# A change to a kernel

A Trainium2 kernel in raw Bass. Each change is traced through the code before it is run; then its result is given, and at the end why.

## The inputs

From the reference program:

~~~python
D_MODEL = 1024
BATCH = 1
SEQ = 512
DEPTH = 2
N_MIXERS = 2
N_POOL_GROUPS = 4
POOL_GROUP = D_MODEL // N_POOL_GROUPS
POOL_WINDOWS = (2, 4, 8, 16)
N_HEADS = 16
QK_NOPE = 64
QK_ROPE = 32
V_HEAD = 64
Q_LORA = D_MODEL // 4
KV_LORA = D_MODEL // 8
ROPE_THETA = 10000.0
D_FF = 11 * D_MODEL // 4
Q_BLOCK = 128
EPS = 1e-6
N_MOD = 9
N_POOL_LAYERS = (DEPTH + 1) // 2
N_MLA_LAYERS = DEPTH // 2
ATTN_SCALE = (QK_NOPE + QK_ROPE) ** -0.5
HEAD_DIM = 64
SB_HEADS = 8
SB_WIDTH = SB_HEADS * HEAD_DIM
NSA_HEADS = 8
NSA_KV_HEADS = 2
NSA_GROUP = NSA_HEADS // NSA_KV_HEADS
NSA_WIDTH = NSA_HEADS * HEAD_DIM
NSA_KV_WIDTH = NSA_KV_HEADS * HEAD_DIM
NSA_BRANCHES = 3
CMP_LEN = 32
CMP_STRIDE = 16
CMP_HIDDEN = 256
SEL_BLOCK = 64
SEL_TOP_N = 8
WINDOW = 512
NORM_EPS = 1e-6
FORCED_BONUS = 1e4
NEG_INF = -1e30
N_IN = 4 * SB_WIDTH + NSA_WIDTH + 6 * NSA_KV_WIDTH + NSA_BRANCHES * NSA_HEADS + NSA_WIDTH + 2 * D_MODEL
_drawn_inputs = setup_inputs
def setup_inputs(seed=0):
    out = dict(first_inputs(seed))
    for name, value in second_inputs(seed + 1).items():
        if name != "x":
            out[name + "_2"] = value
    return out
def setup_inputs(seed=0):
    import zlib
    import numpy as np
    out = dict(_drawn_inputs(seed))
    spreads = {}
    factors = {'pool_b': 3.956,
     'mla_q_norm': 6.183,
     'norm_g_2': 8.0,
     'q_norm_g_2': 8.0,
     'k_norm_g_2': 8.0,
     'cmp_pe_2': 8.0,
     'cmp_b1_2': 8.0}
    for name, (base, spread) in spreads.items():
        noise = np.random.default_rng([zlib.crc32(name.encode()), seed]).standard_normal(out[name].shape)
        drawn = base * np.exp(spread * noise) if base else spread * noise
        out[name] = __import__('jax').numpy.asarray(drawn.astype(out[name].dtype))
    for name, factor in factors.items():
        out[name] = (out[name] * factor).astype(out[name].dtype)
    return out
~~~

## The kernel

This version passes the check below. Parts that the changes do not touch are left out, as marked.

~~~python
from contextlib import ExitStack
import numpy as np
import concourse.bass as bass
from concourse import mybir
ALU = mybir.AluOpType
ACT = mybir.ActivationFunctionType
AXX = mybir.AxisListType.X
F32 = mybir.dt.float32
F32R = mybir.dt.float32r
I32 = mybir.dt.int32
P = 128
D = 1024
S = 512
# ... lines 14 to 28 left out
        self.sem, self.values, self.planned, self.given = sem, {}, 0, 0
# ... lines 30 to 37 left out
    def at(self, label):
        return self.values[label]
    def give(self, instruction, label):
        self.given += 1
        assert self.values[label] == self.given, (label, self.values[label], self.given)
        instruction.then_inc(self.sem, 1)
# ... lines 44 to 46 left out
class Chain:
    def __init__(self, engine, sem):
        self.engine, self.sem, self.n = engine, sem, 0
    def link(self, instruction):
        instruction.then_inc(self.sem, 1)
        self.n += 1
    def sync(self):
        self.engine.wait_ge(self.sem, self.n)
    def step(self, instruction):
        self.link(instruction)
        self.sync()
class Columns:
    def __init__(self):
        self.at, self.n = {}, 0
    def add(self, name, n):
        self.at[name] = self.n
# ... lines 63 to 73 left out
def kernel_program(nc, stream, ada, xT, params, consts, constsr, pool_band, mla_rope, rope_cst,
                   pos, w2, held, out, NU):
    col = param_columns()
    with ExitStack() as ctx:
        top = [(nc.sbuf_base + 63) // 64 * 64]
        def at(name, shape, dt=F32):
            size = 4 * int(np.prod(shape[1:]))
            made = nc.alloc_sbuf_tensor_at(name, shape, dt, offset=top[0])
            top[0] += (size + 31) // 32 * 32
            return made
        x_base = top[0]
        X = at("X", [P, NC, S])
        keys_hi = nc.alloc_sbuf_tensor_at("keys_hi", [P, 2, 2, S], F32R, offset=x_base)
        keys_lo = nc.alloc_sbuf_tensor_at("keys_lo", [P, 2, 2, S], F32R, offset=x_base + 16 * S)
# ... lines 88 to 92 left out
        std_base = top[0]
# ... lines 94 to 96 left out
        ta_base = top[0]
# ... lines 98 to 115 left out
        top[0] = h_base
        y_ffn = at("y_ffn", [P, NC, S])
        top[0] = h_base
        pt2_hi = at("pt2_hi", [P, 2, 4, S], F32R)
        pt2_lo = at("pt2_lo", [P, 2, 4, S], F32R)
        top[0] = region
        a_hi = at("a_hi", [P, NF, S], F32R)
        a_lo = at("a_lo", [P, NF, S], F32R)
        ada_first = nc.alloc_sbuf_tensor_at("ada_first", [P, 2 * NC, D], F32, offset=region)
        ada_raw = at("ada_raw", [P, 2, D])
        ada_acc = at("ada_acc", [P, D])
        top[0] = region
# ... lines 128 to 144 left out
        stage_loaded = sem("stage_loaded")
# ... lines 146 to 149 left out
        act_own, dve_own = sem("act_own"), sem("dve_own")
        prod = Signal(sem("products"))
# ... lines 152 to 165 left out
        part_hi = Signal(sem("part_hi"))
# ... lines 167 to 169 left out
        def bank(g):
            return psum[:, g % 4]
# ... lines 172 to 229 left out
        def plan_pool(L):
# ... lines 231 to 235 left out
            for pair in range(2):
# ... lines 237 to 256 left out
        def split_lo(dve, u, early=False):
# ... lines 258 to 260 left out
            dve.tensor_tensor(w_lo[:, u % RING], raw[:, u % RAW], w_hi[:, u % RING].bitcast(F32),
                              ALU.subtract).then_inc(lo_ready, 1)
# ... lines 263 to 266 left out
        def split_lo_loop(dve, i, per, u):
# ... lines 268 to 270 left out
            dve.tensor_tensor(w_lo[:, u % RING], raw[:, u % RAW], w_hi[:, u % RING].bitcast(F32),
                              ALU.subtract).then_inc(lo_ready, 1)
        def low_gpsimd(pool, u, i=None):
            pool.wait_ge(hi_ready, u + 1 if i is None else i * RING + (u + 1))
            pool.tensor_tensor(w_lo[:, u % RING], raw[:, u % RAW], w_hi[:, u % RING].bitcast(F32),
                               ALU.subtract).then_inc(lo_ready, 1)
# ... lines 277 to 285 left out
        def three_passes(pe, dst, weights, moving, first=True, last=True, skip=False):
            n, total = 0, 3 * len(weights)
            for wi, mi in ((0, 0), (1, 0), (0, 1)):
                for w, m in zip(weights, moving):
                    mm = pe.matmul(dst, w[wi], m[mi], start=(first and n == 0),
# ... lines 291 to 297 left out
        def chunks_of(hi, lo, ks):
            return [(hi[:, k], lo[:, k]) for k in ks]
        def free_bank(pe, g):
            pe.wait_ge(evac.sem, evac.at(("g", g - 4)))
        def dense_first(pe, L, u, g, units, lag=4):
# ... lines 303 to 346 left out
        def full_act(act, L, sources):
            for c, (src, wait) in enumerate(sources):
# ... lines 349 to 366 left out
        def pre_act(act, L, shift=None, between=None):
# ... lines 368 to 381 left out
        def low_dve(dve, L, c, shift):
            dve.wait_ge(part_hi.sem, part_hi.at((L, c)))
            if shift is None:
                op = dve.tensor_tensor(h_lo[:, c], tb[:, c % 2], h_hi[:, c].bitcast(F32), ALU.subtract)
            else:
                op = dve.scalar_tensor_tensor(out=h_lo[:, c], in0=tb[:, c % 2], scalar=mod[:, shift, c:c + 1],
                                              in1=h_hi[:, c].bitcast(F32), op0=ALU.add, op1=ALU.subtract)
            h_ready.give(op, (L, c))
        def column_dve(dve, own_order, to, gains, index, weight=1.0):
# ... lines 391 to 395 left out
        def pre_dve(dve, L, columns, shift=None):
# ... lines 397 to 402 left out
        def post_chunk_act(act, L, n, g, y, scale=1.0 / 32, bias=0.0):
# ... lines 404 to 419 left out
        def post_chunk_dve(dve, own_order, L, n, g, y):
# ... lines 421 to 437 left out
            else:
                own_order.step(product)
                added = dve.tensor_tensor(rstd[:], rstd[:], tb[:, 1], ALU.add)
                if L != "pool" and n < NC - 1:
                    own_order.link(added)
                    dve.wait_ge(sq_ready.sem, sq_ready.at(F) + 2 * n + 2)
                    own_order.link(dve.tensor_tensor(std[:], std[:], sq[:, 0], ALU.add))
# ... lines 445 to 492 left out
        def post_dve(dve, own_order, L, y, after, columns, shift, ahead):
# ... lines 494 to 508 left out
            def move(c):
                own_order.link(dve.tensor_tensor(ta[:, c % 2], y[:, c], psum[:, 6], ALU.mult))
# ... lines 511 to 639 left out
        def ffn_act(act, L, shift, segments):
# ... lines 641 to 648 left out
            def pair(i, q):
# ... lines 650 to 663 left out
            for q in range(2):
                pair(None, q)
            b = 2
            for times, j in segments:
                with act.Fori(0, times) as i:
                    for q in range(4):
                        pair(i, b + q)
# ... lines 671 to 682 left out
        def ffn_dve(dve, own_order, L, gains, mods, segments, j2):
# ... lines 684 to 691 left out
            def pair(i, q, j, rows):
# ... lines 693 to 707 left out
                f = slice(q, q + 1) if i is None else bass.ds(i * 4 + q, 1)
                dve.tensor_tensor(a_lo[:, f, :].rearrange("p a n -> p (a n)"), tb[:, s],
                                  a_hi[:, f, :].bitcast(F32).rearrange("p a n -> p (a n)"),
                                  ALU.subtract).then_inc(evac.sem, 1)
            for q in range(2):
                pair(None, q, None, ())
            b = 2
            for times, j in segments:
                with dve.Fori(0, times) as i:
                    for q in range(4):
                        pair(i, b + q, j, ADA_ROWS[q])
# ... lines 719 to 734 left out
        def pool_pe(pe, L):
            u, g = own[L, "u"], own[L, "g"]
            for group in range(4):
                pair, half = divmod(group, 2)
                s = (u + pair) % RING
                pe.wait_ge(lo_ready, u + pair + 1)
# ... lines 741 to 743 left out
                for t in range(4):
                    tok = slice(t * P, (t + 1) * P)
                    if half == 0:
                        free_bank(pe, g + 4 * pair + t)
                    mm = three_passes(pe, bank(g + 4 * pair + t)[:, 256 * half:256 * half + 256],
                                      [(h_hi[:, 2 * group + k, tok], h_lo[:, 2 * group + k, tok]) for k in range(2)],
                                      ws, first=(half == 0), last=(half == 1), skip=True)
                    if half == 1:
                        prod.give(mm, ("u", u + pair) if t == 3 else ("g", g + 4 * pair + t))
            g += 8
            pe.wait_ge(h_ready.sem, h_ready.at((L, "band")))
            for c in range(NC):
# ... lines 756 to 759 left out
                feat = slice(c * P, (c + 1) * P)
                for t in range(4):
# ... lines 762 to 769 left out
                    if t in (0, 3):
                        edge = slice(0, EDGE) if t == 0 else slice(S - EDGE, S)
# ... lines 772 to 776 left out
        def pool_act(act, L, before):
# ... lines 778 to 784 left out
            for n in range(8):
                if n == 4:
                    split_hi(act, u + 3)
                pair, t = divmod(n, 4)
                evac_split_act(act, g + n, z_hi[:, t, 512 * pair:512 * pair + 512])
# ... lines 790 to 794 left out
        def pool_dve(dve, own_order, L):
            b, scale = col.at["pool_b"], col.at["pool_scale"]
            post_columns(dve, own_order, L)
            own_order.link(dve.tensor_tensor(pool_col[:, 0], bcol[:], par[:, scale:scale + NC], ALU.mult))
# ... lines 799 to 801 left out
            edges = (slice(EDGE, 2 * EDGE), slice(P, P + EDGE))
            own_order.link(dve.tensor_tensor(band_lo[:, 0], band[:, 0, :, edges[0]],
                                             band_hi[:, 0, :, edges[0]].bitcast(F32), ALU.subtract))
            h_ready.give(dve.tensor_tensor(band_lo[:, 1], band[:, 2, :, edges[1]],
                                           band_hi[:, 2, :, edges[1]].bitcast(F32), ALU.subtract), (L, "band"))
            u, g = own[L, "u"], own[L, "g"]
            split_lo(dve, u + 2)
            for n in range(8):
                if n == 4:
                    split_lo(dve, u + 3)
                pair, t = divmod(n, 4)
                cols = slice(512 * pair, 512 * pair + 512)
# ... lines 814 to 857 left out
        def values_pe(pe, L, A, t, passes):
# ... lines 859 to 864 left out
            for n_pass in passes:
                wi, mi = ((0, 0), (1, 0), (0, 1))[n_pass]
                for j in range(n):
                    q, count = A["start"](t, j), n * n_pass + j
                    mm = pe.matmul(dst[:, q:S], A["values"](t, j)[wi],
                                   A["moving"](mi, t, P, j), start=(first and count == 0),
# ... lines 871 to 873 left out
        def softmax_act(act, L, A, extra):
            last = 4 * A["tasks"]
            def hi(k):
# ... lines 877 to 886 left out
            for k in range(last):
# ... lines 888 to 896 left out
                if k:
                    hi(k - 1)
                extra(act, "act", k, 1)
            hi(last - 1)
            extra(act, "act", last)
        def softmax_dve(dve, order, L, A, extra):
# ... lines 903 to 922 left out
            def lo(k):
# ... lines 924 to 927 left out
                turned_lo.give(dve.tensor_tensor(
                    A["place"](1, t, rows, n, i), psum[0:rows, 6 + k % 2, 0:n * P].rearrange("p (a n) -> p a n", n=P),
                    A["place"](0, t, rows, n, i).bitcast(F32), ALU.subtract), (L, k))
            extra(dve, "dve", -1)
            maximum(0)
            for k in range(last):
# ... lines 934 to 936 left out
                if k:
                    lo(k - 1)
                extra(dve, "dve", k, 1)
            lo(last - 1)
# ... lines 941 to 948 left out
        def evac_split_act(act, g, hi, factor=1.0):
            act.wait_ge(prod.sem, prod.at(("g", g)))
            evac_hi.give(act.activation(hi, bank(g), ACT.Copy, scale=factor), g)
        def evac_split_dve(dve, g, hi, lo, factor=1.0):
            dve.wait_ge(evac_hi.sem, evac_hi.at(g))
            evac.give(dve.scalar_tensor_tensor(out=lo, in0=bank(g), scalar=factor, in1=hi.bitcast(F32),
                                               op0=ALU.mult, op1=ALU.subtract), ("g", g))
        top[0] = region
# ... lines 957 to 971 left out
        top[0] = on_base
# ... lines 973 to 975 left out
        top[0] = sq_base
        kv_hi = at("kv_hi", [P, S], F32R)
        kv_lo = at("kv_lo", [P, S], F32R)
        top[0] = mla_end
# ... lines 980 to 1064 left out
        def mla_scores(pe, t, i, dst):
            q, ev = slice(i * P, (i + 1) * P), own["mla", "events"]
# ... lines 1067 to 1090 left out
        def mla_extra(L):
            def product(pe, kind, p):
# ... lines 1093 to 1100 left out
                else:
                    for j in range(4):
                        tok = slice(j * P, (j + 1) * P)
# ... lines 1104 to 1106 left out
            def heads(kind, p):
                hi, lo = (qt_hi, qt_lo) if kind == "q" else (kt_hi, kt_lo)
                return [(slice(64 * side, 64 * side + 64), (2 * p + side) % 4, hi, lo) for side in range(2)]
            def values_view(g):
                return bank(g).rearrange("p (a b n) -> p a b n", a=4, b=2)
            def high(act, kind, p):
# ... lines 1113 to 1127 left out
                else:
                    act.wait_ge(prod.sem, prod.at(("g", g)))
                    for side, (rows, slot, hi, _) in enumerate(heads(kind, p)):
                        op = act.activation(hi[rows, slot], bank(g)[rows], ACT.Copy,
                                            scale=ATTN_SCALE if kind == "q" else 1.0)
                    evac_hi.give(op, g)
            def low(dve, kind, p):
# ... lines 1135 to 1139 left out
                if kind == "v":
                    op = dve.tensor_tensor(vt_lo[:, p % 2, :, 0:3:2, :], values_view(g),
                                           vt_hi[:, p % 2, :, 0:3:2, :].bitcast(F32), ALU.subtract)
                else:
                    for rows, slot, hi, lo in heads(kind, p):
                        op = dve.scalar_tensor_tensor(out=lo[rows, slot], in0=bank(g)[rows],
                                                      scalar=ATTN_SCALE if kind == "q" else 1.0,
                                                      in1=hi[rows, slot].bitcast(F32), op0=ALU.mult,
                                                      op1=ALU.subtract)
# ... lines 1149 to 1221 left out
        def split_value_act(act, label, src, hi, factor=1.0):
            act.wait_ge(scaled.sem, scaled.at(label))
            part_hi.give(act.activation(hi, src, ACT.Copy, scale=factor), label)
        def split_value_dve(dve, label, src, hi, lo):
            dve.wait_ge(part_hi.sem, part_hi.at(label))
            h_ready.give(dve.tensor_tensor(lo, src, hi.bitcast(F32), ALU.subtract), label)
        def mla_act(act, order, L):
            u, g = own[L, "u"], own[L, "g"]
            def zeros(c):
                tile = (qt_hi, qt_lo, kt_hi, kt_lo)[c // 2]
                rows, first = ((slice(96, 128), 0), (slice(0, 32), 1))[c % 2]
# ... lines 1233 to 1252 left out
            for rows, first in ((slice(64, 96), 0), (slice(32, 64), 1)):
# ... lines 1254 to 1276 left out
        def mla_dve(dve, order, L):
# ... lines 1278 to 1299 left out
            dve.wait_ge(part_hi.sem, part_hi.at((L, "rot", "k")))
            for rows, first in ((slice(64, 96), 0), (slice(32, 64), 1)):
                op = dve.tensor_tensor(kt_lo[rows, first:4:2], tb[rows, 1:2].broadcast_to((32, 2, S)),
                                       kt_hi[rows, first:4:2].bitcast(F32), ALU.subtract)
            h_ready.give(op, (L, "rot", "k"))
            u, g = u + 4, g + 4
            for r in range(4):
                dve.wait_ge(prod.sem, prod.at(("g", g + r)))
                evac.give(dve.tensor_scalar(rotary(r), bank(g + r), ATTN_SCALE, None, ALU.mult), ("g", g + r))
            def by_cosine(r):
                dve.wait_ge(evac.sem, evac.at(("g", g + r)))
                dve.wait_ge(h_ready.sem, h_ready.at((L, "rot", r - 2 if r >= 2 else "k")))
                order.link(dve.tensor_tensor(tb[:, r % 2], rotary(r), mrope[:, 0], ALU.mult))
            def by_sine(r):
                dve.wait_ge(sums.sem, sums.at((L, "rot", r)))
                order.step(dve.tensor_tensor((std, rstd)[r % 2][:], psum[:, ROTARY_BANKS[r % 2]], mrope[:, 1],
                                             ALU.mult))
                scaled.give(dve.tensor_tensor(tb[:, r % 2], tb[:, r % 2], (std, rstd)[r % 2][:], ALU.add),
                            (L, "rot", r))
            for first in (0, 2):
                by_cosine(first)
                by_cosine(first + 1)
                by_sine(first)
                by_sine(first + 1)
                for r in (first, first + 1):
                    split_value_dve(dve, (L, "rot", r), tb[:, r % 2], qr_hi[:, r], qr_lo[:, r])
            dve.wait_ge(part_hi.sem, part_hi.at((L, "zeros")))
            softmax_dve(dve, order, L, mla_attention, mla_extra(L))
            u, g = own[L, "wo"], own[L, "wog"]
            split_lo(dve, u)
            split_lo(dve, u + 1)
            out_dve(dve, order, L, u, g, y_ffn)
            follow(dve, order, L, y_ffn)
        def out_dve(dve, order, L, u, g, y):
            post_columns(dve, order, L)
            for n in range(NC):
                split_lo(dve, u + n + LEAD)
                post_chunk_dve(dve, order, L, n, g, y)
        TAB = S + 32
        top[0] = region
        ya_hi = at("ya_hi", [P, 4, S], F32R)
        ya_lo = at("ya_lo", [P, 4, S], F32R)
# ... lines 1342 to 1357 stand in the diff
        top[0] = hybrid
        cload = at("cload", [P, NCONSTR, P])
        top[0] = hybrid
        nq_hi = at("nq_hi", [P, 4, S], F32R)
        q_lo_base = top[0]
        nq_lo = at("nq_lo", [P, 4, S], F32R)
        after_q = top[0]
        rotated_k = at("rotated_k", [P, 2, S])
        kc_hi = at("kc_hi", [P, 2, 32], F32R)
        kc_lo = at("kc_lo", [P, 2, 32], F32R)
        top[0] += 4 * (2 * S - 4 * 32)
        nv_hi = at("nv_hi", [P, 4, 2, 3, 64], F32R)
        nv_lo = at("nv_lo", [P, 4, 2, 3, 64], F32R)
        zb_base = top[0]
        zb = at("zb", [P, 4, S])
        rope_base = top[0]
        rcos = at("rcos", [P, TAB])
        rsin = at("rsin", [P, TAB])
        f_hi = at("f_hi", [P, 992], F32R)
        f_lo_base = top[0]
        f_lo = at("f_lo", [P, 992], F32R)
        hid = at("hid", [P, 2, 62])
        w2s = at("w2s", [P, 2, 256])
        kc_base = top[0]
        vc_hi = at("vc_hi", [P, 3, 64], F32R)
        vc_lo = at("vc_lo", [P, 3, 64], F32R)
        rc = at("rc", [P, 6])
        halves = at("halves", [P, 24])
        pn_base = top[0]
        pn = at("pn", [P, 2, S])
        pt_base = top[0]
        def shared(name, tile, shape, dt=F32):
            return nc.alloc_sbuf_tensor_at(name, shape, dt, offset=tile)
        rotated_q = shared("rotated_q", q_lo_base, [P, 4, S])
        f_sum = [shared("f_sum0", f_lo_base, [P, 992]), shared("f_sum1", pn_base, [P, 992])]
        f1_hi = shared("f1_hi", ta_base, [P, 992], F32R)
        f1_lo = shared("f1_lo", pn_base, [P, 992], F32R)
        inv_hi = shared("inv_hi", std_base, [P, S], F32R)
        inv_lo = shared("inv_lo", rstd_base, [P, S], F32R)
        pick = shared("pick", zb_base + 4 * S, [P, 12 * 64], F32R)
        nf = at("nf", [P, 6, S])
        zk = at("zk", [P, 2, 2, S // 2])
        top[0] = pt_base
# ... lines 1401 to 1403 left out
        ma_first = nc.alloc_sbuf_tensor_at("ma_first", [P, 4, S], F32, offset=ta_base)
        gate_b = nc.alloc_sbuf_tensor_at("gate_b", [P, NC, S], F32, offset=region)
        top[0] = rope_base
        pt1.append([at("pt1b_hi", [P, 13, P], F32R), at("pt1b_lo", [P, 13, P], F32R)])
        assert top[0] <= kc_base
        top[0] = mod_base
# ... lines 1410 to 1412 left out
        top[0] = pt_base
# ... lines 1414 to 1416 left out
        top[0] = after_q
        mg_hi = at("mg_hi", [P, NC, S], F32R)
        mg_lo_two = at("mg_lo_two", [P, 2, S], F32R)
        mg_lo_six = nc.alloc_sbuf_tensor_at("mg_lo_six", [P, 6, S], F32R, offset=rope_base)
# ... lines 1421 to 1425 left out
        weights_lo = Signal(sem("sb_weights_split"))
# ... lines 1427 to 1430 left out
        for pair in range(4):
            MERGE += [("ga", 2 * pair, 3 * pair), ("ga", 2 * pair + 1, 3 * pair + 1),
                      ("a", 2 * pair, 3 * pair + 2), ("a", 2 * pair + 1, 3 * pair + 2)]
# ... lines 1434 to 1452 left out
        def plan_hybrid(l):
# ... lines 1454 to 1463 left out
            if l == 0:
                part_hi.plan("crr")
# ... lines 1466 to 1483 left out
            for k in range(16):
                for signal in (zs, logs, softplus, exponent, weights, weights_lo):
                    signal.plan((L, k))
            for h in range(8):
                if h % 2 == 0:
                    prod.plan(("sb", L, h))
                else:
                    prod.plan(("g", cur.g))
                    prod.values["sb", L, h] = prod.planned
# ... lines 1493 to 1587 left out
                part_hi.plan((L, "mg", n))
                h_ready.plan((L, "mg", n))
            own[L, "ud"], own[L, "gd"] = cur.u, cur.g
            for n in range(NC):
                plan_unit(cur.g)
                evac.plan(("g", group()))
            own[L, "after"] = cur.g - NC
        def stream_ready(before, c):
            if isinstance(before, tuple):
                return evac.sem, evac.at(("g", own[before, "after"] + c))
            return x_ready.sem, x_ready.at((before, c))
        def natural_pe(pe, u, g, per_unit, width, units_of, between=None):
            for m in range(units_of):
                if m and between is not None:
                    between(m)
                pe.wait_ge(lo_ready, u + m + 1)
                s = (u + m) % RING
                ks = range(per_unit * m, min(per_unit * (m + 1), NC))
                for t in range(4):
                    tok = slice(t * P, (t + 1) * P)
                    if m == 0:
                        free_bank(pe, g + t)
                    mm = three_passes(
                        pe, bank(g + t)[:, 0:width], [(h_hi[:, k, tok], h_lo[:, k, tok]) for k in ks],
                        [(w_hi[:, s, (k - ks[0]) * width:(k - ks[0] + 1) * width],
                          w_lo[:, s, (k - ks[0]) * width:(k - ks[0] + 1) * width]) for k in ks],
                        first=(m == 0), last=(m == units_of - 1))
                    if m == units_of - 1 and t < 3:
                        prod.give(mm, ("g", g + t))
                prod.give(mm, ("u", u + m))
        def sb_blocks(L, m):
            h, e = divmod(m, 2)
            if e == 0:
                return [(3, slice(3 * P, S), 4 + h % 2, 0), (2, slice(2 * P, S), 4 + h % 2, P)]
            g = own[L, "sbg", 0] + h // 2 + (2 if h % 2 else 0)
            return [(1, slice(P, S), 6 + h % 2, 0), (0, slice(0, S), g % 4, 0)]
        def sb_spans(L, m):
            blocks_of = sb_blocks(L, m)
            if m % 2 == 0:
                return [(psum[:, blocks_of[0][2], 0:3 * P], slice(0, 3 * P))]
            return [(psum[:, b, 0:S - j * P], slice(SB_AT[j], SB_AT[j] + S - j * P)) for j, _, b, _ in blocks_of]
# ... lines 1629 to 1636 stand in the diff
                    return
                h = m // 2
                if m >= 4:
                    pe.wait_ge(weights.sem, weights.at((L, m - 4)))
                if m % 4 == 3 and h // 2 >= 2:
                    pe.wait_ge(evac.sem, evac.at(("g", own[L, "sbg", h // 2 - 2])))
                k_hi, k_lo = sb_keys(h // 2)
                for j, q, b, at_ in sb_blocks(L, m):
                    keys = slice(j * P, (j + 1) * P)
                    three_passes(pe, psum[:, b, at_:at_ + S - j * P],
                                 [(k_hi[:, h % 2, keys], k_lo[:, h % 2, keys])],
                                 [(ya_hi[:, h // 2, q], ya_lo[:, h // 2, q])],
                                 first=(at_ == 0), last=False, skip=True)
                    mm = pe.matmul(psum[:, b, at_:at_ + P], crr[:, R_IDENT], crr[:, R_STRICT_T], start=False,
                                   stop=True, skip_group_check=True)
                zs.give(mm, (L, m))
            def accumulate(m):
                pe.wait_ge(softplus.sem, softplus.at((L, m)))
                for j, q, b, at_ in sb_blocks(L, m):
                    for jj in range(j, 4):
                        dst = psum[:, b, at_ + (jj - j) * P:at_ + S - j * P]
                        for part in (sp_hi, sp_lo):
                            mm = pe.matmul(dst, crr[:, R_NEGTRI if jj == j else R_NEGONES],
                                           part[:, m // 2 % 2, SB_AT[jj]:SB_AT[jj] + S - jj * P],
                                           start=False, stop=True, skip_group_check=True)
                exponent.give(mm, (L, m))
            def values(h):
                g = own[L, "sbg", h // 2]
                pe.wait_ge(weights_lo.sem, weights_lo.at((L, 2 * h + 1)))
                if h % 2 == 0:
                    free_bank(pe, g)
                n = 0
# ... lines 1669 to 1675 stand in the diff
                prod.give(mm, ("sb", L, h))
            z(0)
# ... lines 1678 to 1686 stand in the diff
                if m < 16:
                    act.wait_ge(zs.sem, zs.at((L, m)))
                    if m >= 2:
                        act.wait_ge(softplus.sem, softplus.at((L, m - 2)))
                    for src, to in sb_spans(L, m):
                        order.link(act.activation(sb_t[:, to], src, ACT.Abs))
                    order.sync()
                    order.link(act.activation(sb_t[:, sb_all(m)], sb_t[:, sb_all(m)], ACT.Exp, scale=-1.0))
            def logarithms(m):
                if m < 16:
                    order.sync()
                    logs.give(act.activation(sb_t[:, sb_all(m)], sb_t[:, sb_all(m)], ACT.Ln, bias=1.0), (L, m))
            def weigh(m):
                act.wait_ge(exponent.sem, exponent.at((L, m)))
                if m >= 2:
                    act.wait_ge(weights_lo.sem, weights_lo.at((L, m - 2)))
                spans = sb_spans(L, m)
                for n, (src, to) in enumerate(spans):
                    op = act.activation(sb_w[:, to], src, ACT.Exp)
                    if n + 1 < len(spans):
                        order.link(op)
                    else:
                        weights.give(op, (L, m))
            act.preload_act_table_set("natural_log_exp_and_others")
            exps(0)
# ... lines 1712 to 1723 stand in the diff
            part_hi.give(act.activation(ya_hi[:, p], rstd[:], ACT.Copy), (L, "ya", p))
        def sb_dve(dve, order, L):
            def softpluses(m):
                dve.wait_ge(logs.sem, logs.at((L, m)))
                if m >= 4:
                    dve.wait_ge(exponent.sem, exponent.at((L, m // 2 * 2 - 3)))
                for src, to in sb_spans(L, m):
                    order.link(dve.scalar_tensor_tensor(out=sb_t[:, to], in0=src, scalar=0.0,
                                                        in1=sb_t[:, to], op0=ALU.max, op1=ALU.add))
                order.sync()
                t, hi, lo = sb_t[:, sb_all(m)], sp_hi[:, m // 2 % 2, sb_all(m)], sp_lo[:, m // 2 % 2, sb_all(m)]
# ... lines 1735 to 1746 stand in the diff
                    dve.wait_ge(prod.sem, prod.at(("g", g)))
                    if p:
                        dve.wait_ge(h_ready.sem, h_ready.at((L, "ya", p - 1)))
                    dve.wait_ge(value.sem, value.at((L, "za", p)))
                    evac.give(dve.tensor_tensor(rstd[:], bank(g), za[:, p], ALU.mult), ("g", g))
                else:
                    dve.wait_ge(part_hi.sem, part_hi.at((L, "ya", p)))
                    h_ready.give(dve.tensor_tensor(ya_lo[:, p], rstd[:], ya_hi[:, p].bitcast(F32),
# ... lines 1755 to 1767 stand in the diff
                return t // 6, t % 6 // 3, t % 3
            def run(pe, t, i, dst):
                c, side, b = parts(t)
                if t == 2 and i == 0:
                    pe.wait_ge(h_ready.sem, h_ready.at((L, "rot", 6)))
                    pe.wait_ge(evac.sem, evac.at(("g", own[L, "gb"] + G_W[1])))
                q = slice(i * P, (i + 1) * P)
                w = (i + 1) * P if b < 2 else 32
                moving = ((keys_hi[:, side, b, 0:w], keys_lo[:, side, b, 0:w]) if b < 2 else
                          (kc_hi[:, side], kc_lo[:, side]))
                three_passes(pe, dst, [(nq_hi[:, c, q], nq_lo[:, c, q])], [moving], last=False,
                             skip=True)
                if b < 2:
                    return pe.matmul(dst[:, i * P:(i + 1) * P], crr[:, R_IDENT], crr[:, R_CAUSAL],
                                     start=False, stop=True, skip_group_check=True)
                return pe.matmul(dst, crr[:, R_IDENT], crr[:, R_NEG31, 32 * i:32 * i + 32],
                                 start=False, stop=True, skip_group_check=True)
            def values(t, j):
                c, side, b = parts(t)
                pick = ((lambda v: v[:, j, b, side:side + 2, :]) if b < 2 else
                        (lambda v: v[:, side:side + 2, :]))
                pair = (nv_hi, nv_lo) if b < 2 else (vc_hi, vc_lo)
                return tuple(pick(v).rearrange("p a n -> p (a n)") for v in pair)
            def free(pe, g, t):
                if t >= 12:
                    pe.wait_ge(evac.sem, evac.at(("g", own[L, "ng", t // 6 - 2])))
            def gate(t, i):
                c, side, b = parts(t)
                g = 8 * (1, 2, 0)[b] + 4 * side + c
                return gt[:, i, g:g + 1]
            return {
                "tasks": 24, "width": lambda t, i: (i + 1) * P if t % 3 < 2 else 32, "scores": run,
                "gate": gate, "parts": {1: (0,), 2: (1,), 3: (2,)}, "p": pn, "slots": 2,
                "place": lambda m, t, rows, n, i: pt1[t % 2][m][0:rows, i:i + 3 * n - 2:3, :],
                "moving": lambda m, t, rows, j: pt1[t % 2][m][0:rows, 4 * j:3 * j + 4, :]
                .rearrange("p a n -> p (a n)"),
                "rows": lambda t: P if t % 3 < 2 else 32, "blocks": lambda t: 4 if t % 3 < 2 else 1,
                "start": lambda t, j: j * P, "values": values, "ident": ident[:],
                "group": lambda t: (own[L, "ng", t // 6], t % 6 == 0, t % 6 == 5, sparse_out(t // 6)),
                "free": free,
                "bank7": (L, "n", 6),
# ... lines 1809 to 1817 left out
        def merge_pe(pe, L, k):
            for x in range(MERGE_STEP * k, MERGE_STEP * (k + 1)):
# ... lines 1820 to 1825 left out
                (wi, mi), c = ((0, 0), (1, 0), (0, 1))[n // per], n % per
                weight = unit_blocks(u, [c if kind != "a" else 4 * (i % 2) + c])[0][wi]
                moving = ((ya_hi, ya_lo) if kind == "a" else (h_hi, h_lo))[mi][:, c]
# ... lines 1829 to 1858 left out
        def nsa_extra(L):
            def run(eng, who, k, phase=0):
# ... lines 1861 to 1887 left out
                for s in steps:
# ... lines 1889 to 1894 left out
                    else:
                        eng.wait_ge(part_hi.sem, part_hi.at((L, "yb", c)))
                        h_ready.give(eng.tensor_tensor(nq_lo[:, c], rstd[:], nq_hi[:, c].bitcast(F32),
                                                       ALU.subtract), (L, "yb", c))
# ... lines 1899 to 1927 left out
        def item_sine_dve(dve, order, L, n):
# ... lines 1929 to 1931 left out
            order.link(dve.tensor_tensor(item(n)[1], item(n)[1], tb[:, n % 2], ALU.add))
# ... lines 1933 to 1939 left out
        def inverses_dve(dve, L):
# ... lines 1941 to 1943 left out
            h_ready.give(dve.tensor_tensor(inv_lo[0:2 * ITEMS], rstd[0:2 * ITEMS],
                                           inv_hi[0:2 * ITEMS].bitcast(F32), ALU.subtract), (L, "inv"))
# ... lines 1946 to 1955 left out
        SIDES = ((slice(0, 64), 0), (slice(64, 128), 1))
        def item_hi_act(act, L, n):
# ... lines 1958 to 1961 left out
            for rows, side in SIDES:
                op = act.activation(keys_hi[rows, side, n - 4], rotated_k[rows, n - 4], ACT.Copy)
            part_hi.give(op, (L, "rot", n))
        def item_lo_dve(dve, order, L, n):
# ... lines 1966 to 1969 left out
            for rows, side in SIDES:
                op = dve.tensor_tensor(keys_lo[rows, side, n - 4], rotated_k[rows, n - 4],
                                       keys_hi[rows, side, n - 4].bitcast(F32), ALU.subtract)
            h_ready.give(op, (L, "rot", n))
        def key_zeros_dve(dve, order, l):
            dve.wait_ge(x_held, 16 * (l + 1))
            for rows, side in SIDES:
                for tile in (keys_hi, keys_lo):
                    order.link(dve.memset(tile[rows, 1 - side].bitcast(F32), 0.0))
        KEY = {"x": slice(0, 32), "turned": slice(32, 64), "scratch": slice(64, 96)}
# ... lines 1980 to 2012 left out
        def key_lo_dve(dve, L):
            dve.wait_ge(part_hi.sem, part_hi.at((L, "rot", 6)))
            for rows, side in SIDES:
                op = dve.tensor_tensor(kc_lo[rows, side], tb[rows, 1, KEY["turned"]], kc_hi[rows, side].bitcast(F32),
                                       ALU.subtract)
            h_ready.give(op, (L, "rot", 6))
        def hybrid_pe(pe, l):
# ... lines 2020 to 2031 left out
            if l == 0:
                pe.wait_ge(part_hi.sem, part_hi.at("crr"))
# ... lines 2034 to 2131 left out
        def hybrid_act(act, order, l, before):
# ... lines 2133 to 2142 left out
            if l == 0:
                for k, c in enumerate((ONES64, PERM64)):
                    act.dma_start(crf[:, k], consts[:, c * P:(c + 1) * P]).then_inc(stage_loaded, 16)
                act.dma_start(cload[:].rearrange("p a n -> p (a n)"), constsr).then_inc(stage_loaded, 16)
            if l == 0:
                act.wait_ge(stage_loaded, own[L, "loaded0"])
                part_hi.give(act.activation(crr[:], cload[:], ACT.Copy), "crr")
# ... lines 2150 to 2173 left out
            act.wait_ge(prod.sem, prod.at(("sb", L, 7)))
# ... lines 2175 to 2263 left out
            u = own[L, "ud"]
            preload(act, ACT.Sqrt)
            for n in range(NC):
                split_hi(act, u + n + LEAD)
        def tables_dve(dve, order, L):
            a, t = flat(ta, TAB), flat(pn, TAB)
            dve.wait_ge(stage_loaded, own[L, "loaded1"])
            order.step(dve.tensor_copy(a[:, 0:S], posi[:]))
            order.step(dve.tensor_reduce(t[:, 0:32], a[:, 0:S].rearrange("p (a b) -> p a b", b=16), AXX, ALU.add))
            order.link(dve.tensor_scalar(a[:, S + 31:S + 32], t[:, 31:32], 1.0 / 32, None, ALU.mult))
            order.step(dve.tensor_tensor(a[:, S:S + 31], t[:, 0:31], t[:, 1:32], ALU.add))
            order.step(dve.tensor_scalar(a[:, S:S + 31], a[:, S:S + 31], 1.0 / 32, None, ALU.mult))
            order.step(dve.tensor_scalar(a, a, rc[:, 0:1], None, ALU.mult))
            magic = 1.5 * 2 ** 23
            two_pi = 6.283185307179586
            c1 = 6.28125
            c2 = 2029.0 / 2 ** 20
            c3 = two_pi - c1 - c2
            for k in range(2):
                r = flat((tb, sq)[k], TAB)
                order.step(dve.tensor_scalar(t, a, 1 / two_pi, 0.25 * k, ALU.mult, ALU.add))
                order.step(dve.tensor_scalar(t, t, magic, None, ALU.add))
                order.step(dve.tensor_scalar(t, t, magic, None, ALU.subtract))
                order.step(dve.scalar_tensor_tensor(out=r, in0=t, scalar=-c1, in1=a, op0=ALU.mult, op1=ALU.add))
                order.step(dve.scalar_tensor_tensor(out=r, in0=t, scalar=-c2, in1=r, op0=ALU.mult, op1=ALU.add))
                order.step(dve.scalar_tensor_tensor(out=r, in0=t, scalar=-c3, in1=r, op0=ALU.mult, op1=ALU.add))
                if k:
                    order.step(dve.tensor_scalar(r, r, two_pi / 4, None, ALU.add))
                scaled.give(dve.tensor_scalar(r, r, 3.1415925, -3.1415925, ALU.min, ALU.max), (L, "angle", k))
            dve.wait_ge(value.sem, value.at((L, "trig", 1)))
            order.step(dve.tensor_scalar(rsin[:], rsin[:], rc[:, 1:2], None, ALU.mult))
        def hybrid_dve(dve, order, l):
            L = ("hy", l)
            attention = nsa_attention(l)
            ng = col.at["norm_g_2"] + 8 * l
            if l == 1:
                full_dve(dve, L)
                pre_dve(dve, L, par[:, ng:ng + 8])
            u, g = own[L, "ua"], own[L, "ga"]
            order.link(dve.memset(va_hi[:, :, :, 1, :].bitcast(F32), 0.0))
            order.step(dve.memset(va_lo[:, :, :, 1, :].bitcast(F32), 0.0))
            for c in range(8):
# ... lines 2306 to 2312 stand in the diff
                    dve.wait_ge(x_held, 16 * (l + 1))
                dve.wait_ge(evac_hi.sem, evac_hi.at(g + c))
                hi, lo = sb_keys(c - 4)
                for rows, side in SIDES:
                    op = dve.tensor_tensor(lo[rows, side], bank(g + c)[rows], hi[rows, side].bitcast(F32), ALU.subtract)
                evac.give(op, ("g", g + c))
            for m in range(4):
                split_lo(dve, u + 8 + m + LEAD)
            key_zeros_dve(dve, order, l)
            for t in range(4):
                dve.wait_ge(evac_hi.sem, evac_hi.at(g + 8 + t))
                evac.give(dve.tensor_tensor(
                    va_lo[:, t, :, 0:3:2, :], bank(g + 8 + t).rearrange("p (a b n) -> p a b n", a=4, b=2),
                    va_hi[:, t, :, 0:3:2, :].bitcast(F32), ALU.subtract), ("g", g + 8 + t))
            for c in range(4):
                split_lo(dve, u + 12 + c + LEAD)
                dve.wait_ge(prod.sem, prod.at(("g", g + 12 + c)))
                evac.give(dve.tensor_copy(za[:, c], bank(g + 12 + c)), ("g", g + 12 + c))
            sb_dve(dve, order, L)
            u, g = own[L, "ub"], own[L, "gb"]
            order.link(dve.memset(nv_hi[:, :, :, 1, :].bitcast(F32), 0.0))
            order.link(dve.memset(nv_lo[:, :, :, 1, :].bitcast(F32), 0.0))
            order.link(dve.memset(kcf[:], 0.0))
            order.link(dve.memset(vc_lo[:].bitcast(F32), 0.0))
            order.link(dve.memset(kc_hi[:].bitcast(F32), 0.0))
            order.link(dve.memset(kc_lo[:].bitcast(F32), 0.0))
            scaled.give(dve.memset(vc_hi[:].bitcast(F32), 0.0), (L, "vc"))
            order.step(dve.memset(halves[:], 0.0))
            order.link(dve.memset(halves[0:64, 10:11], 1.0))
            order.link(dve.memset(halves[64:128, 11:12], 1.0))
            c = col.at["q_norm_2"] + l
            order.link(dve.tensor_scalar(qgain[:], par[:, c:c + 1], 0.125, None, ALU.mult))
            order.sync()
            tables_dve(dve, order, L)
            for kv in range(2):
                dve.wait_ge(prod.sem, prod.at(("g", g + kv)))
                for side in range(2):
                    for odd in range(2):
                        op = dve.tensor_copy(zk[64 * odd:64 * odd + 64, kv, side],
                                             bank(g + kv)[64 * side:64 * side + 64, odd:S:2])
                        if side + odd < 2:
                            order.link(op)
                evac.give(op, ("g", g + kv))
            for kv in range(2):
                pe_col = col.at["cmp_pe"] + 32 * l + 16 * kv
                dve.wait_ge(evac.sem, evac.at(("g", g + kv)))
                for side in range(2):
                    for a in range(2):
# ... lines 2361 to 2367 left out
                        else:
                            order.link(op)
# ... lines 2370 to 2378 left out
            for t in range(4):
                dve.wait_ge(evac_hi.sem, evac_hi.at(g + G_N + t))
                order.link(dve.tensor_tensor(
                    nv_lo[:, t, :, 0:3:2, :],
                    bank(g + G_N + t)[:, 0:256].rearrange("p (a b n) -> p a b n", a=2, b=2),
                    nv_hi[:, t, :, 0:3:2, :].bitcast(F32), ALU.subtract))
# ... lines 2385 to 2401 left out
            for t in range(4):
                op = dve.tensor_scalar(gt[:, t, 0:8], gt[:, t, 0:8], rc[:, 2 + t:3 + t], None, ALU.mult)
                if t < 3:
                    order.link(op)
# ... lines 2406 to 2423 left out
            evac.give(dve.tensor_tensor(
                vc_lo[0:NCMP, 0:3:2, :], bank(g + G_W[1])[0:NCMP, 0:P].rearrange("p (a n) -> p a n", a=2),
                vc_hi[0:NCMP, 0:3:2, :].bitcast(F32), ALU.subtract), ("g", g + G_W[1]))
# ... lines 2427 to 2429 left out
            def merge_lo(n):
                dve.wait_ge(part_hi.sem, part_hi.at((L, "mg", n)))
                h_ready.give(dve.scalar_tensor_tensor(out=mg_lo(n), in0=sq[:, n % 2], scalar=0.5,
                                                      in1=mg_hi[:, n].bitcast(F32), op0=ALU.mult,
                                                      op1=ALU.subtract), (L, "mg", n))
# ... lines 2435 to 2573 left out
def hybrid_units(units, blocks, w_in, cmp_w1, w_up_a, w_up_b, w_out):
# ... lines 2575 to 2599 left out
    merge = np.concatenate([m for pair in pairs for m in pair] + [units(gate_b), units(b)])
# ... lines 2601 to 2606 left out
def constants():
# ... lines 2608 to 2627 left out
    for g, w in enumerate((2, 4, 8, 16)):
# ... lines 2629 to 2706 left out
~~~

## The check

Each version is built for the chip and then run in the instruction-level simulator with its race detector on. The run must end, and the outputs must be finite and agree with the reference within bounds. A version can fail by a data race, a semaphore race, a deadlock, NaN or inf, wrong values, a read of memory that it has not written, or a refusal by the build. The simulator fills memory that was never written with NaN and refuses most reads of bytes that still belong to an earlier tile.

## Change 1, to the kernel above

~~~diff
--- before.py
+++ after.py
@@ -1342,16 +1342,26 @@
         crr = at("crr", [P, NCONSTR, P], F32R)
         crf = at("crf", [P, 2, P])
         hybrid = top[0]
-        ka_hi = at("ka_hi", [P, 2, 2, S], F32R)
-        ka_lo = at("ka_lo", [P, 2, 2, S], F32R)
+        ka_base = top[0]
+        ka = at("ka", [P, 2, 2, 2, S], F32R)
         va_hi = at("va_hi", [P, 4, 4, 3, 64], F32R)
         va_lo = at("va_lo", [P, 4, 4, 3, 64], F32R)
         za = at("za", [P, 4, S])
         SB_AT, SB_ALL = {3: 0, 2: P, 1: 3 * P, 0: 6 * P}, 10 * P
         sp_hi = at("sp_hi", [P, 2, SB_ALL], F32R)
         sp_lo = at("sp_lo", [P, 2, SB_ALL], F32R)
-        wt_hi = at("wt_hi", [P, SB_ALL], F32R)
-        wt_lo = at("wt_lo", [P, SB_ALL], F32R)
+        WT_LAST = SB_AT[0]
+        wt_hi = [at("wt_hi0", [P, SB_ALL], F32R),
+                 nc.alloc_sbuf_tensor_at("wt_hi1", [P, SB_ALL], F32R, offset=ka_base)]
+        wt_lo0 = at("wt_lo0", [P, SB_ALL], F32R)
+        wt_lo1 = nc.alloc_sbuf_tensor_at("wt_lo1", [P, WT_LAST], F32R, offset=ka_base + 4 * SB_ALL)
+        wt_lo1_last = nc.alloc_sbuf_tensor_at("wt_lo1_last", [P, S], F32R, offset=std_base)
+        def weights_low(h, span):
+            if h % 2 == 0:
+                return wt_lo0[:, span]
+            if span.start >= WT_LAST:
+                return wt_lo1_last[:, span.start - WT_LAST:span.stop - WT_LAST]
+            return wt_lo1[:, span]
         sb_t = nc.alloc_sbuf_tensor_at("sb_t", [P, SB_ALL], F32, offset=ta_base)
         sb_w = nc.alloc_sbuf_tensor_at("sb_w", [P, SB_ALL], F32, offset=sq_base)
         assert top[0] <= nc.sbuf_usable_end, (top[0], nc.sbuf_usable_end)
@@ -1629,8 +1639,9 @@
         def sb_all(m):
             return slice(0, 3 * P) if m % 2 == 0 else slice(3 * P, SB_ALL)
         def sb_keys(pair):
-            hi, lo = (ka_hi, ka_lo) if pair < 2 else (keys_hi, keys_lo)
-            return hi[:, :, pair % 2], lo[:, :, pair % 2]
+            if pair < 2:
+                return ka[:, pair, 0], ka[:, pair, 1]
+            return keys_hi[:, :, pair % 2], keys_lo[:, :, pair % 2]
         def sb_pe(pe, L):
             def z(m):
                 if m >= 16:
@@ -1669,7 +1680,8 @@
                 for wi, mi in ((0, 0), (1, 0), (0, 1)):
                     for j in range(4):
                         v = (va_hi, va_lo)[wi][:, j, h // 2, h % 2:h % 2 + 2, :].rearrange("p a n -> p (a n)")
-                        mm = pe.matmul(bank(g)[:, j * P:S], v, (wt_hi, wt_lo)[mi][:, SB_AT[j]:SB_AT[j] + S - j * P],
+                        span = slice(SB_AT[j], SB_AT[j] + S - j * P)
+                        mm = pe.matmul(bank(g)[:, j * P:S], v, weights_low(h, span) if mi else wt_hi[h % 2][:, span],
                                        start=(n == 0 and h % 2 == 0), stop=(n == 11 and h % 2 == 1),
                                        skip_group_check=True)
                         n += 1
@@ -1678,9 +1690,9 @@
             z(1)
             for m in range(16):
                 z(m + 2)
+                accumulate(m)
                 if m % 2 == 1 and m >= 3:
                     values((m - 3) // 2)
-                accumulate(m)
             values(7)
         def sb_act(act, order, L):
             def exps(m):
@@ -1712,12 +1724,13 @@
             logarithms(0)
             for m in range(16):
                 exps(m + 1)
+                logarithms(m + 1)
                 if m:
                     weigh(m - 1)
-                logarithms(m + 1)
-                if m % 4 == 2 and m >= 6:
-                    sb_out_act(act, L, (m - 6) // 4)
+                if m % 4 == 0 and m >= 8:
+                    sb_out_act(act, L, (m - 8) // 4)
             weigh(15)
+            sb_out_act(act, L, 2)
             sb_out_act(act, L, 3)
         def sb_out_act(act, L, p):
             act.wait_ge(evac.sem, evac.at(("g", own[L, "sbg", p])))
@@ -1735,12 +1748,20 @@
                 order.step(dve.tensor_copy(hi, t))
                 softplus.give(dve.tensor_tensor(lo, t, hi.bitcast(F32), ALU.subtract), (L, m))
             def split_weights(m):
-                if m % 2 == 0 and m:
-                    dve.wait_ge(prod.sem, prod.at(("sb", L, m // 2 - 1)))
+                h = m // 2
+                if m % 2 == 0 and h >= 2:
+                    dve.wait_ge(prod.sem, prod.at(("sb", L, h - 2)))
                 dve.wait_ge(weights.sem, weights.at((L, m)))
-                w, hi, lo = sb_w[:, sb_all(m)], wt_hi[:, sb_all(m)], wt_lo[:, sb_all(m)]
-                order.step(dve.tensor_copy(hi, w))
-                weights_lo.give(dve.tensor_tensor(lo, w, hi.bitcast(F32), ALU.subtract), (L, m))
+                order.step(dve.tensor_copy(wt_hi[h % 2][:, sb_all(m)], sb_w[:, sb_all(m)]))
+                spans = [sb_all(m)]
+                if m % 4 == 3:
+                    spans = [slice(spans[0].start, WT_LAST), slice(WT_LAST, SB_ALL)]
+                for n, span in enumerate(spans):
+                    op = dve.tensor_tensor(weights_low(h, span), sb_w[:, span], wt_hi[h % 2][:, span].bitcast(F32),
+                                           ALU.subtract)
+                    if n + 1 < len(spans):
+                        order.link(op)
+                weights_lo.give(op, (L, m))
             def out(p, phase):
                 g = own[L, "sbg", p]
                 if phase == 0:
@@ -1755,13 +1776,15 @@
                                                    ALU.subtract), (L, "ya", p))
             for m in range(16):
                 softpluses(m)
-                if m:
-                    split_weights(m - 1)
-                if m % 4 in (2, 3) and m >= 6:
-                    out((m - 6) // 4, m % 4 - 2)
+                if m >= 2:
+                    split_weights(m - 2)
+                if m % 4 < 2 and m >= 8:
+                    out((m - 8) // 4, m % 4)
+            split_weights(14)
             split_weights(15)
-            out(3, 0)
-            out(3, 1)
+            for p in (2, 3):
+                out(p, 0)
+                out(p, 1)
         def nsa_attention(l):
             L = ("hy", l)
             def parts(t):
@@ -2306,7 +2329,7 @@
                 split_lo(dve, u + c + LEAD)
                 if c < 4:
                     rows, side = SIDES[c % 2]
-                    order.link(dve.memset((ka_hi, ka_lo)[c // 2][rows, 1 - side].bitcast(F32), 0.0))
+                    order.link(dve.memset(ka[rows, :, c // 2, 1 - side].bitcast(F32), 0.0))
                     evac_split_dve(dve, g + c, ya_hi[:, c], ya_lo[:, c], 0.125)
                     continue
                 if c == 6:
~~~

### Trace

1. Hunks in order.
- Allocation: `ka_hi`/`ka_lo` become `ka` [P,2,2,2,S]. `wt_hi`/`wt_lo` become pairs: `wt_hi0` and `wt_lo0` new, `wt_hi1` and `wt_lo1` over `ka`, `wt_lo1_last` at `std_base`.
- `sb_keys`: indexes `ka` as [pair, hi/lo].
- `values`: picks the weights by `h % 2`.
- PE loop: `accumulate(m)` before `values`.
- ACT loop: `logarithms(m + 1)` before `weigh(m - 1)`; `sb_out_act` at m = 8, 12, then 2 and 3 at the end.
- `split_weights`: waits for `("sb", L, h - 2)`, two low writes when m % 4 == 3.
- DVE loop: `split_weights(m - 2)`; `out` at m = 8, 9, 12, 13, then pairs 2 and 3.
- `hybrid_dve`: the zero memset on `ka`.

2. Bytes. `ka` is 8·512·4 = 16384, the same as the old 8192 + 8192, so `va_hi` and all later tiles keep their offsets. `wt_hi1` covers 0–5120 from `ka_base`. `wt_lo1` starts at 4·1280 = 5120 and holds 768·4 = 3072, ending at 8192. `ka[:, 0]` ends at 8192 exactly, so pair 1 is untouched. `wt_lo1_last` is 2048 bytes, the size that `inv_hi` also takes at `std_base`.

3. Are the keys complete under the new indexing? The old tile was [side, pair]; now `ka[:, pair, 0]` is [side, S], and the evacuation writes `lo[rows, side]`. The memset `ka[rows, :, c // 2, 1 - side]` over c = 0..3 takes hi side 1, hi side 0, lo side 1, lo side 0, for both pairs. All the opposite-side rows are zeroed, on disjoint partitions from the evacuated rows. The bytes are covered.

4. Does `wt_hi1` overwrite pair 0 keys that are still read? Pair 0 is read by z(0)..z(3). The first write is `split_weights(2)`, in DVE trip 4, after `softpluses(4)` has waited for logs(4). ACT waited for zs(4) before producing those logs. Matmuls complete in program order, as the Trainium skill's tensor engine page states, so z(3) has finished. That closes it.

5. Can buffer h%2 be rewritten while `values` reads it? Split m = 4 (h = 2) waits for ("sb", 0), m = 6 for ("sb", 1), m = 14 for ("sb", 5). Odd m follows its even partner on DVE. The reader waits for `weights_lo.at((L, 2 * h + 1))`, the last write of head h. For h = 1 the last write is the [768,1280) piece; the earlier one is issued before it on a FIFO engine and precedes it in completion. The same multi-span signalling stands in `weigh`.

6. Do the spans match? Values use [0,128), [128,384), [384,768), [768,1280). With h odd, only j = 0 has start >= 768 and goes to `wt_lo1_last[0:512]`. Split m%4 == 2 writes [0,384), m%4 == 3 writes [384,768) and [768,1280). Each byte is written under its own tile before its read. The output dtype is F32R, as before; both SBUF inputs start at partition 0.

7. Other users of `std` in this phase? The printed `out` uses `rstd` only, and `sb_t` starts at `ta_base`. Earlier readers of `std` cannot all be listed, as some of those lines are left out; ACT work issued before `sb_act` precedes weights(3), for which split 3 waits. `inv_hi` comes in the later phase; the end of `sb_act` waits for evac of pair 3, which follows values(7).

8. `nq_hi` also lies on bytes 0–8192. DVE's own next-phase writes follow `out(3, 1)`. ACT ends with `sb_out_act(3)`, whose evac needs product 7. Values(7), the last reader of `wt_hi1`, is therefore over.

9. PSUM banks, relative to the first group. z for odd m: 1→0, 3→2, 5→1, 7→3, 9→2, 11→0, 13→3, 15→1. Values pair p uses bank p, taking the groups as consecutive since their planning is partly left out. Trip 3: values(0) on 0, live 2 and 1. Trip 7: values(2) on 1, live 3 and 2. Trip 9: values(3) on 1, live 2 and 0. Trip 13: values(5) on 2, live 3 and 1. Trip 15: values(6) on 3, live 1. No `start` clears the bits of a live score. Moving `accumulate` changes none of this, since bank m is not values' bank.

10. Bank reuse: z(11), issued in PE trip 9, waits for evac of pair 0, now given in DVE trip 8. z(15) in trip 13 waits for pair 1, given in DVE trip 12. Could either stall for ever? DVE trip 8 needs logs(8) (ACT trip 7, zs(8) from PE trip 6), exponent(5), weights(6) (ACT trip 7), product of values(1) (PE trip 5). None needs PE trip 9. Trip 12 is the same shifted by four.

11. General cycle. PE trip m: z(m+2) needs weights(m-2), ACT trip m-1. Accumulate(m) needs softplus(m), DVE trip m. Values needs weights_lo(m-2), DVE trip m after softplus(m), which needs weights(m-2). ACT trip m: zs(m+1) from PE m-1, softplus(m-1) from DVE m-1, exponent(m-1) from PE m-1, weights_lo(m-3) from DVE m-1. DVE trip m: logs(m) from ACT m-1. Every edge goes back or to an already satisfied point.

12. ACT trip 8 ends by waiting for evac 0, DVE trip 8, which needs only ACT trip 7. DVE trip 9 phase 1 waits for that ACT copy. It closes.

13. The tail: split 14 waits for product 5 (PE trip 13) and weights(14) (ACT trip 15). Split 15 waits for weights(15), which needs exponent(15) and weights_lo(13) (DVE trip 15). Values(7) then runs. `out(2,0)`, ACT copy 2, `out(2,1)`, `out(3,0)`, ACT copy 3, `out(3,1)` alternate without a cycle. Pair labels go 0, 1, 2, 3, and weights_lo 0..15, so `give` assertions hold.

14. Scratch. `sb_w` for m is rewritten only after weights_lo(m-2). `sb_t` for m+1 after softplus(m-1). `sp_hi` at m = 9 waits for exponent(5), exactly its m-4 reader. In `logarithms`, `order.sync()` stands between Exp and Ln though `weigh` no longer does. `rstd` for pair p waits for h_ready p-1 and is read by ACT before it. The delayed `ya_hi[:, p]` writes come later than the last z of the pair.

15. Nothing found fails. The riskiest new accesses are `wt_hi1` over the pair 0 keys, closed by the `logs`/`zs` wait before `split_weights(2)`, and `wt_lo1_last` over `std`, whose hidden users remain a small risk. The forecast is a pass.

Verdict before the run: it passes the check (chance of passing: 88 in 100).

### Result

The version failed with a data race.

~~~text
RaceCondition: Single-core race (core 0)
WRITE(ka_111) without proper synchronization with prior op WRITE(cload_124) that updates stage_loaded to 96, but this WRITE only waited on stage_loaded >= 48. The prior op is SDMA packets on HWDGE queue of Activation (qActDynamicHW) engines 0,1,2,3,4,5,6,7,8,9,10,11,12,13,14,15 (#39 on engine 0).
Prior Instruction I-15482 : ACT DMACopy out=[dt.float32@cload_124_set:[[768, 128], [1, 768]]] in=[dt.float32@constsr_in_set:[[768, 128], [1, 768]]] queue=qActDynamicHW mode=Copy oob_is_err=True cce_op=AluOpType.bypass single_packet=False ant_dge_precooked=True  update:S[stage_loaded]+=16
Current Instruction I-20651 : DVE Memset wait:S[dve_own]>=269 out=[dt.float32@ka_111_set+512:[[4096, 64], [2048, 2], [1, 512]]] mode=Const constant=0  update:S[dve_own]++1
~~~

## Trying a fix

The message sets the ACT DMA that fills `cload`, raising `stage_loaded` to 96, against a DVE memset of `ka` ordered only behind 48. `cload` starts at `hybrid`, as `ka` does, and holds 768 elements per partition. The memset covers 64 partitions from element 512 in runs of 512: `ka[rows, :, c // 2, 1 - side]` at c = 0, so elements 512 to 767 collide. The old c = 0 memset began at element 1024 of `ka_hi`, past `cload`; the c = 1 memset from element 0 came after `evac_split_dve` had waited for `evac_hi` of `g`. The changed memset line, on the new layout, lost that. A repair can put the zeros that touch the bytes of `cload` behind ACT's read of `cload`. Placing each after its own `evac_split_dve` supplies the proven wait in both layers; trace step 3 counted bytes, not tenants.

~~~diff
--- before.py
+++ after.py
@@ -2330,6 +2330,6 @@
                 if c < 4:
                     rows, side = SIDES[c % 2]
+                    evac_split_dve(dve, g + c, ya_hi[:, c], ya_lo[:, c], 0.125)
                     order.link(dve.memset(ka[rows, :, c // 2, 1 - side].bitcast(F32), 0.0))
-                    evac_split_dve(dve, g + c, ya_hi[:, c], ya_lo[:, c], 0.125)
                     continue
                 if c == 6:
~~~

At c = 0 the memset now follows the wait for `evac_hi` of `g`, which ACT gives after its copy out of `cload`. The four links keep their count, and the last zeros still precede the evacuations of c = 4 to 7, on which the score matmuls likely wait. No wait is added, and the memset that moves behind the evacuation's waits increments only `dve_own`, on which only DVE waits, so no new deadlock. What remains is a second fault hidden so far, most likely an unseen user of `std` under `wt_lo1_last`. Chance of passing: 84 in 100.

The patched version stopped with an error in the simulator.

~~~text
RuntimeError: an output partially overlaps an input of the same instruction, and the engine reads and writes as it goes rather than reading the whole input first, so it would read bytes it has already written. Use disjoint tensors, an exact alias, or a layout whose writes trail its reads.
~~~

### A second try, on top of the first

The race is gone, and the run now stops on another fault that it hid. The message names no instruction. Of the changed ones, only the last low write of odd heads can fit: `weights_low(h, span)` at `wt_lo1_last`, on `std_base`, with `sb_w[:, 768:1280]` as input. `sb_w` takes 5120 bytes from `sq_base`; `kv_hi` and `kv_lo` suggest 4096 for `sq`. If `std` follows it, as is likely, the last 1024 bytes of `sb_w` are the first half of `wt_lo1_last`, shifted against the elements read. The tile needs 2048 bytes of its own. The printed tiles from `hybrid` end at 79872 with `wt_lo0`; the later ones end at 82048 with `zk`. A tile after `wt_lo0` ends at 81920, inside `zk`, whose start already lies under `wt_lo0`.

~~~diff
--- before.py
+++ after.py
@@ -1356,5 +1356,5 @@
         wt_lo0 = at("wt_lo0", [P, SB_ALL], F32R)
         wt_lo1 = nc.alloc_sbuf_tensor_at("wt_lo1", [P, WT_LAST], F32R, offset=ka_base + 4 * SB_ALL)
-        wt_lo1_last = nc.alloc_sbuf_tensor_at("wt_lo1_last", [P, S], F32R, offset=std_base)
+        wt_lo1_last = at("wt_lo1_last", [P, S], F32R)
         def weights_low(h, span):
             if h % 2 == 0:
~~~

Output and inputs become disjoint, and the low weights no longer share bytes with the tail of `sb_w`. DVE writes `zk` only after `out(3, 1)`, behind the product of head 7, so the last reads are over. The new risks are the space assertion, likely met since `zk` reaches 128 bytes further, and a left-out tile alive there during this phase. A third hidden fault also stays possible. Chance of passing: 86 in 100.

The patched version passed the check.

The pass bears out the race's cause and shows that moving `wt_lo1_last` removes the overlap; that `std` directly follows `sq` remains a guess at left-out lines. The first hunk alone did not pass, the second was never run alone, and the patched version was not run on a chip. The line in which ACT gives `evac_hi` of `g` is left out, so that it stands behind the copy out of `cload` is inferred, and the runs without the race agree with it. It cures both faults. It gives up the early zeros, each now behind its own evacuation, and 2048 bytes of space after `wt_lo0`. No other printed place needs mending.

## Why change 1 failed

The race's rule comes from the message and the code: bytes that another engine reuses, as DVE does here after ACT, need a semaphore path from the earlier DMA and from its reader. The Trainium skill's DMA page likewise gives completion only at the full count. Before the change, the one hi memset that touched bytes of `cload` came at c = 1, after a wait on ACT work issued behind the `crr` copy. A chip can be harmed: late constants would overwrite the zeros, or early zeros would enter `crr`.

The second rule comes from the second message: an output may be disjoint from an input, exactly alias it, or overlap it with writes that trail the reads, but its writes must not run ahead of the reads. If `std` follows `sq`, output element i lands on the bytes of input element i + 256, so the first 256 writes destroy the last 256 inputs before they are read. A chip would then compute wrong low weights for odd heads. Before the change `wt_lo` had bytes of its own.

The trace in hindsight. Step 3 closed on "All the opposite-side rows are zeroed" and "The bytes are covered", which proves coverage of the tile but not ownership of the bytes at that moment. Step 2 recounted the size of `ka` and the later offsets, yet never listed the other tiles at `hybrid`. The printed `top[0] = hybrid` followed by `cload = at("cload", [P, NCONSTR, P])` shows the alias. Six constants appear by name in the printed uses (`R_IDENT`, `R_STRICT_T`, `R_NEGTRI`, `R_NEGONES`, `R_CAUSAL`, `R_NEG31`), at 512 bytes each. That reaches past byte 2048, where the new c = 0 memset begins.

Step 8 examined `nq_hi` as a later owner; no step examined the earlier owner.

Step 7 looked for uses of `std` by name. It did not ask how far `sb_w` runs from `sq_base`: 5120 bytes, against the 4096 that `kv_hi` and `kv_lo` take there. Step 15 did name `wt_lo1_last` as a risk, but only through hidden users of `std`; the patched version gives that tile its own bytes. Step 14 let `sb_w` be rewritten after `weights_lo(m-2)`, and step 5 looked only at the splits as writers of the weight buffers. If `std` follows `sq`, `weigh(5)` could also overwrite `wt_lo1_last` while `values(1)` still read it, since both wait for `weights_lo` of 3 and `weigh(5)` does not wait for the product of head 1.

To carry over. When a tile's axes are reordered over aliased memory, recompute the byte range of each initialising write, in issue order, against the tile that held those bytes before. A write that moves into such a range must be ordered, directly or through other waits, after the earlier DMA and its reader, even if total size and coverage are unchanged. Before a tile is placed at another's base, list the tiles that may run over that base from below, above all the inputs of its own writer.
